# A change to a kernel

A Trainium2 kernel in raw Bass. Each change is traced through the code before it is run; then its result is given, and at the end why.

## The inputs

From the reference program:

~~~python
D_MODEL = 2048
BATCH = 1
SEQ = 256
DEPTH = 1
MIX_WIDTH = D_MODEL
DIFF_WIDTH = MIX_WIDTH // 2
MLA_WIDTH = MIX_WIDTH - DIFF_WIDTH
DH_DIFF = 64
DV_DIFF = 2 * DH_DIFF
H_DIFF = DIFF_WIDTH // DV_DIFF
QK_NOPE = 128
QK_ROPE = 64
QK_HEAD = QK_NOPE + QK_ROPE
V_MLA = 128
H_MLA = MLA_WIDTH // V_MLA
Q_LORA = 512
KV_LORA = 256
ROPE_THETA = 10000.0
D_FF = ((8 * D_MODEL + 3 * 256 - 1) // (3 * 256)) * 256
REL_BUCKETS = 32
REL_MAX_DIST = 128
Q_BLOCK = 128
EPS = 1e-6
Q_DIFF_COLS = H_DIFF * 2 * DH_DIFF
K_DIFF_COLS = H_DIFF * 2 * DH_DIFF
V_DIFF_COLS = H_DIFF * DV_DIFF
IN_COLS = Q_DIFF_COLS + K_DIFF_COLS + V_DIFF_COLS + Q_LORA + KV_LORA + QK_ROPE
N_MEM = 256
BRANCH_W = 1024
N_BRANCH = 3
CHUNK = 128
SG_GROUPS = 8
SG_GROUP_W = BRANCH_W // SG_GROUPS
SSM_GROUP_W = 16
SSM_GROUPS = BRANCH_W // SSM_GROUP_W
SSM_STATE = 64
XA_HEADS = 4
XA_HEAD_DIM = BRANCH_W // XA_HEADS
N_IN = 7 * BRANCH_W + N_BRANCH * D_MODEL
DT_MIN = 1e-3
DT_MAX = 1e-1
EIG_CLIP = 1e-4
def setup_inputs(seed=0):
    out = dict(first_inputs(seed))
    for name, value in second_inputs(seed + 1).items():
        if name != "x":
            out[name + "_2"] = value
    return out
def setup_inputs(seed=0):
    import zlib
    import numpy as np
    out = dict(_drawn_inputs(seed))
    spreads = {}
    factors = {'g_norm1': 8.0,
     'g_q_diff': 8.0,
     'g_k_diff': 8.0,
     'lambda_vecs': 8.0,
     'g_subln': 23.774,
     'g_q_a': 8.0,
     'g_kv_a': 8.0,
     'g_q_mla': 8.0,
     'g_k_mla': 8.0,
     'g_norm2': 7.068,
     'mem_norm_g_2': 41.711,
     'sg_ln_g_2': 42.456,
     'sg_ln_b_2': 64.0,
     'ssm_a_re_2': 64.0,
     'ssm_a_im_2': 26.352,
     'ssm_log_dt_2': 27.616,
     'ssm_b_re_2': 35.032,
     'ssm_b_im_2': 37.008,
     'ssm_c_re_2': 36.416,
     'ssm_c_im_2': 37.72,
     'glu_w_2': 27.0,
     'glu_b_2': 64.0,
     'pre_norm_g_2': 4.963,
     'post_norm_g_2': 8.0,
     'sg_w_2': 2.723,
     'sg_b_2': 8.0,
     'ssm_d_2': 8.0}
    for name, (base, spread) in spreads.items():
        noise = np.random.default_rng([zlib.crc32(name.encode()), seed]).standard_normal(out[name].shape)
        drawn = base * np.exp(spread * noise) if base else spread * noise
        out[name] = __import__('jax').numpy.asarray(drawn.astype(out[name].dtype))
    for name, factor in factors.items():
        out[name] = (out[name] * factor).astype(out[name].dtype)
    return out
~~~

## The kernel

This version passes the check below. Parts that the changes do not touch are left out, as marked.

~~~python
from contextlib import ExitStack, contextmanager
import numpy as np
import concourse.bass as bass
from concourse import mybir
F32 = mybir.dt.float32
F32R = mybir.dt.float32r
ALU = mybir.AluOpType
ACT = mybir.ActivationFunctionType
AXX = mybir.AxisListType.X
P = 128
SEQ = 256
TT = SEQ // P
D = 2048
KD = D // P
W = 512
# ... lines 16 to 19 left out
BW = 1024
IN2 = 7 * BW + 3 * D
SLOTS = 4
RING = 4
AW = 2 * W
LAMBDA_INIT = 0.2
# ... lines 26 to 40 left out
SMALL_DMAS = 8
S0 = "gggg"
# ... lines 43 to 46 left out
IN_ORDER = (6, 7, 0, 1, 2, 3, 4, 5)
G8 = "gggggggg"
B2 = "bbg" * 8
B7 = "gbgbgbgbgbgbgbg"
N0 = "gbgbgbgbgbgbgg"
D_EVEN = "gbgbgbgbgbgbgbgb"
D_FIRST = "ggggggggbbbbbbbb"
D_LATE = "ggggbbgbbgbbgbbg"
RING_AGAIN = (8, 9)
BY_RING = 7
QUARTERS = 4
TAU = 64
# ... lines 59 to 65 stand in the diff
          "a0", "a1", "a2", "a3", "read2", "x0", "x1", "x2", "x3", "read3", "y00", "y01", "y10", "y11", "b0", "b1", "b2", "b3",
          "m0", "m1", "m2", "m3", "m4", "m5", "m6", "m7"])
TILE = {name: k for k, name in enumerate(TILES)}
# ... lines 69 to 71 left out
class Place:
    SERIES = ("raw", "ring", "fold", "unit", "block", "chunk", "ada", "head", "norm", "tanh", "high", "link")
    def __init__(self, engine, name, link):
        self.engine, self.name, self.sem = engine, name, link
        self.n = dict.fromkeys(self.SERIES, 0)
        self.i, self.per = None, {}
    def at(self, series, ahead=0):
        v = self.n[series] + ahead
        return v if self.i is None or not self.per.get(series) else self.i * self.per[series] + v
    def step(self, series, k=1):
        self.n[series] += k
    def slot(self, series, slots):
        assert self.i is None or self.per.get(series, 0) % slots == 0
        return self.n[series] % slots
    def behind(self, start, u):
        return start + u - self.n["unit"]
    def landed(self):
        v = 16 * (self.n["raw"] // SLOTS + 1)
        return v if self.i is None else self.i * (16 * self.per["raw"] // SLOTS) + v
    def link(self, ins):
        ins.then_inc(self.sem, 1)
        self.step("link")
        self.engine.wait_ge(self.sem, self.at("link"))
    @contextmanager
    def loop(self, key, count, **per):
        if self.sem is not None:
            per["link"] = LINKS.get((self.name, key), 0)
        before = dict(self.n)
# ... lines 100 to 108 left out
def build(nc, t, out):
    ctx = ExitStack()
    with ctx:
        def sb(name, shape, dt=F32, stack=ctx):
            return stack.enter_context(nc.sbuf_tensor(name, shape, dt))
        def sem(name):
            return ctx.enter_context(nc.semaphore(name))
        sb("front", [P, 96])
        raw = sb("raw", [P, SLOTS, 2, W])
        w_hi = sb("w_hi", [P, SLOTS, 2, W], F32R)
        w_lo = sb("w_lo", [P, SLOTS, 2, W], F32R)
        x_hi = sb("x_hi", [P, KD, SEQ], F32R)
        x_lo = sb("x_lo", [P, KD, SEQ], F32R)
        kv_mem = sb("kv_mem", [P, 4096])
        mem_kT = kv_mem[:, 0:2048].rearrange("p (k t) -> p k t", t=SEQ)
        mem_v = kv_mem[:, 2048:4096].rearrange("p (a n) -> p a n", a=TT)
# ... lines 125 to 127 left out
        ident = sb("ident", [P, P])
# ... lines 129 to 133 left out
        mod_cols = sb("mod_cols", [P, 4, KD])
        comb = sb("comb", [P, 3, KD])
# ... lines 136 to 138 left out
        stats = sb("stats", [P, 12, TT])
        head_stats = sb("head_stats", [P, 64])
        lam = sb("lam", [P, 8])
# ... lines 142 to 152 left out
        def col(name, k=0, n=1):
            at = ROWS[name][0] + k
            return cols[:, at:at + n]
        with ExitStack() as ph:
# ... lines 157 to 164 stand in the diff
            lv_rows = sb("lv_rows", [P, 4, 64], stack=ph)
            rb_rows = sb("rb_rows", [32, HD], stack=ph)
            rb_wide = sb("rb_wide", [32, P], stack=ph)
            onehot = sb("onehot", [32, W], stack=ph)
            rb_line = sb("rb_line", [P, W], stack=ph)
# ... lines 170 to 234 left out
        wide_c = [prep[:, (4 + k) * BW:(5 + k) * BW] for k in range(2)]
        sgw = prep[:, BW:2 * BW].rearrange("p (g n) -> p g n", n=P)
# ... lines 237 to 239 left out
        psum = ctx.enter_context(nc.psum_tensor("psum", [P, 8, W], F32))
        line_dram = nc.dram_tensor("rel_line", (HD, P, W), F32, kind="Internal").ap()
        x1_dram = nc.dram_tensor("x1_kept", (P, TT * D), F32, kind="Internal").ap()
# ... lines 243 to 248 stand in the diff
        tile_free = [sem("tile0_free"), sem("tile1_free")]
        chunks_turned, chunks_high, chunks_taken = sem("chunks_turned"), sem("chunks_high"), sem("chunks_taken")
        ada_summed, ada_taken = sem("ada_summed"), sem("ada_taken")
        norm_asked, norm_given = sem("norm_asked"), sem("norm_given")
# ... lines 253 to 255 left out
        rows_in, mem_in, x_in, small_in, gate_b_in = (sem(n) for n in ("rows_in", "mem_in", "x_in", "small_in", "gate_b_in"))
        consts_set, c_tanh = sem("consts_set"), sem("c_tanh")
        mem_scaled, x_scaled, comb_set = sem("mem_scaled"), sem("x_scaled"), sem("comb_set")
        line_summed, line_set, line_out, bias_in = (sem(n) for n in ("line_summed", "line_set", "line_out", "bias_in"))
        heads_spread = sem("heads_spread")
        lam_dots, lam_exp = sem("lam_dots"), sem("lam_exp")
# ... lines 262 to 276 left out
        y_summed, y_squared, y_poly, y_tanh, y_set = (sem("y_" + n) for n in ("summed", "squared", "poly", "tanh", "set"))
# ... lines 278 to 282 left out
        def tok_view(x):
            return x.rearrange("(a p) n -> p a n", p=P)
        def pair(p):
            return psum[:, 2 * p:2 * p + 2, :]
        block = ctx.enter_context(nc.Block())
        @block.sync
        def _(sp):
            pl = Place(sp, "sp", None)
            views = {n: rows_view(t[n]) for n in (
                "w_ada", "w_in", "w_q_b", "w_kv_b", "w_out", "w_gate", "w_up", "w_down", "xa_wk", "xa_wv",
                "w_in_2", "glu_w", "w_branch", "w_out_2")}
            def walk(name, k, c, width=W):
# ... lines 295 to 300 stand in the diff
                    if kind == "b":
                        s = pl.slot("ring", RING)
                        sp.wait_ge(ring_used, pl.at("ring", 1))
                        sp.dma_start(ring[:, s, :], views["w_ada"][:, k, c:c + AW]).then_inc(ring_landed[s], 16)
                        pl.step("ring")
# ... lines 306 to 312 stand in the diff
                        pl.step("fold")
                    else:
                        name, k, c, width = next(src)
                        sp.dma_start(raw[:, s, :, 0:width], views[name][:, k:k + 2, bass.ds(c, width)]).then_inc(landed[s], 16)
                    pl.step("raw")
            def first_weights():
                for name, c in (("xa_wk", 0), ("xa_wv", 0), ("xa_wk", W), ("xa_wv", W)):
                    for k in range(0, KD, 2):
                        yield name, k, c, W
                for b in IN_ORDER:
# ... lines 323 to 333 stand in the diff
            load(A4)
            for b in range(3):
                load(C_Q[b], walk("w_q_b", 0, b * W, W))
            for b in range(4):
                load("g", walk("w_kv_b", 0, b * W, W))
            load(A8)
            for b in range(4):
                if b == 0:
                    load(D_FIRST[:8], walk("w_out", 0, 0, W))
                    sp.wait_ge(head_done, 2 + 16)
# ... lines 344 to 375 left out
            with pl.loop("w_out_2", 2, raw=16) as i:
                load(S0 + S0, walk("w_out_2", 0, i * 2 * W, W))
                load(S0 + S0, walk("w_out_2", 0, i * 2 * W + W, W))
            for a in range(TT):
                for h in range(2):
                    sp.wait_ge(out_set, 2 * a + h + 1)
                    sp.dma_start(tok_view(out)[:, a, h * BW:(h + 1) * BW], out_t[:, a, h * BW:(h + 1) * BW]).then_inc(stored, 16)
            sp.wait_ge(stored, 16 * 2 * TT)
        @block.tensor
# ... lines 385 to 391 stand in the diff
            pe.sem_inc(chunks_taken, 2)
            pe.sem_inc(ada_taken, 1)
            pe.sem_inc(head_done, 2)
            pe.sem_inc(tanh_used, 1)
            def turn(srcs, rows=P):
                bank = 4 + pl.slot("chunk", 2)
                pe.wait_ge(chunks_taken, pl.at("chunk", 1))
                for j, src in enumerate(srcs):
                    r = src.shape[0]
                    last = pe.transpose(psum[0:src.shape[1], bank, j * P:j * P + r], src, ident[0:r, 0:r])
                last.then_inc(chunks_turned, 1)
                pl.step("chunk")
            def turn_all(x, tiles):
                for k in range(0, tiles, 2):
                    turn([x[:, a, (k + j) * P:(k + j + 1) * P] for j in range(2) for a in range(TT)])
            def operand_ready():
                pe.wait_ge(chunks_taken, pl.at("chunk", 2))
            def banks_free():
                operand_ready()
                pe.wait_ge(pair_taken[0], (pl.n["block"] + 1) // 2 + 1)
                pe.wait_ge(pair_taken[1], pl.n["block"] // 2 + 1)
            state = {}
            def begin(hi, lo, tile, units, width=W):
                state.update(hi=hi, lo=lo, tile=tile, u=0, units=units, width=width)
            def multiply(seg):
                for kind in seg:
                    if kind != "g":
                        pl.step("fold")
                        pl.step("ring" if kind == "b" else "raw")
                        continue
                    pl.step("raw")
                    b, u, units, width = pl.slot("block", 2), state["u"], state["units"], state["width"]
                    if u == 0:
                        pe.wait_ge(pair_taken[b], pl.at("block", 0) // 2 + 1 if pl.i is None else taken_value(b))
                    pe.wait_ge(raw_used, pl.at("raw", SLOTS))
                    s = pl.slot("unit", SLOTS)
                    for a in range(TT):
                        for kk in range(2):
                            k = state["tile"] + 2 * u + kk
                            cut = slice(a * P, (a + 1) * P)
                            for n, (x, w) in enumerate(((state["hi"], w_hi), (state["lo"], w_hi), (state["hi"], w_lo))):
                                last = pe.matmul(pair(b)[:, a, 0:width], x[:, k, cut], w[:, s, kk, 0:width],
                                                 start=(u == 0 and kk == 0 and n == 0),
                                                 stop=(u == units - 1 and kk == 1 and n == 2))
                    last.then_inc(units_multiplied, 1)
                    pl.step("unit")
                    state["u"] += 1
                    if state["u"] == units:
                        pl.step("block")
            def taken_value(b):
                return pl.i * (pl.per["block"] // 2) + (pl.n["block"] // 2 + 1)
            def sum_ada():
                g = pl.n["ada"]
                if g < BY_RING:
                    pe.wait_ge(ring_used, RING + KD * (g + 1))
                elif g in RING_AGAIN:
                    pe.wait_ge(ring_used, RING + KD * (g + 1 - RING_AGAIN[0] + BY_RING))
                else:
                    pe.wait_ge(raw_used, pl.at("raw", SLOTS))
                pe.wait_ge(ada_taken, pl.at("ada", 1))
                at = sums_of(g)
                if g // 2 in (2, 5):
                    for j in range(2):
                        last = pe.matmul(psum[:, 6 + j, :], ones[:, :], at[:, j * W:(j + 1) * W], start=True, stop=True)
                else:
                    for j in range(8):
# ... lines 458 to 480 stand in the diff
                for u in range(8):
# ... lines 482 to 510 stand in the diff
                pe.wait_ge(chunks_taken, pl.at("chunk", 1))
                for j, k in enumerate((18, 8, 13, 20, 21)):
                    last = pe.transpose(psum[:, bank, j * 32:(j + 1) * 32], sm[:, k, :], ident[0:32, 0:32])
                last.then_inc(chunks_turned, 1)
                pl.step("chunk")
# ... lines 516 to 519 left out
            for n in range(1, 8):
                begin(x_hi, x_lo, 0, 8, in_width(IN_ORDER[n]))
                seg = B7 if n < 7 else G8
# ... lines 523 to 538 left out
            def turn_first():
                pe.wait_ge(ada_taken, pl.at("ada", 1))
                pe.wait_ge(chunks_taken, pl.at("chunk", 2))
# ... lines 542 to 546 left out
            def score_first():
                for s, bank in enumerate((0, 5)):
                    pe.wait_ge(head_taken, s + 1)
                    if s == 0:
                        pe.wait_ge(pair_taken[0], (pl.n["block"] + 1) // 2 + 1)
# ... lines 552 to 611 left out
            pe.wait_ge(pair_taken[0], (pl.n["block"] + 1) // 2 + 1)
            pe.wait_ge(chunks_taken, pl.at("chunk", 2))
            pe.wait_ge(head_max, 2)
            turn_diff(2)
            pe.wait_ge(pair_taken[1], pl.n["block"] // 2 + 1)
# ... lines 617 to 829 left out
            pe.wait_ge(chunks_taken, pl.at("chunk", 1))
# ... lines 831 to 847 left out
            pe.wait_ge(tile_free[0], TILE["B2"] // 2 + 1)
# ... lines 849 to 961 left out
        def _(act):
            pl = Place(act, "act", act_link)
            act.dma_start(ident[:, :], t["ident"]).then_inc(c_in, 16)
            for name, source in WIDE_ROWS.items():
# ... lines 966 to 973 stand in the diff
                        s, r = pl.slot("unit", SLOTS), pl.slot("raw", SLOTS)
                        act.wait_ge(landed[r], pl.landed())
                        act.wait_ge(units_multiplied, pl.at("unit", 1))
                        act.activation(w_hi[:, s, :, 0:width], raw[:, r, :, 0:width], ACT.Copy).then_inc(hi_ready, 1)
                        pl.step("unit")
                    pl.step("raw")
            def high(hi, scales=None, shifts=None, bank=None):
                c = pl.slot("chunk", 2)
                act.wait_ge(chunks_turned, pl.at("chunk", 1))
                if bank is None:
                    bank = 4 + c
                else:
                    act.wait_ge(chunks_taken, pl.at("chunk", 1))
                if scales is None:
                    src = psum[:, bank, :]
                else:
# ... lines 990 to 993 left out
                    src = turned[:, c, :]
                act.activation(hi, src.rearrange("p (k t) -> p k t", t=SEQ), ACT.Copy).then_inc(chunks_high, 1)
                pl.step("chunk")
            def high_all(hi, tiles, scale=None, shift=None):
                for k in range(0, tiles, 2):
                    high(hi[:, k:k + 2, :], scale and [scale(k), scale(k + 1)], shift and [shift(k), shift(k + 1)])
            def high_and_split(hi, kinds, scale=None, shift=None):
                for k in range(0, KD, 2):
                    high(hi[:, k:k + 2, :], scale and [scale(k), scale(k + 1)], shift and [shift(k), shift(k + 1)], 4 + k // 2 % 4)
                    split(kinds)
            def skip_chunks(n):
                pl.step("chunk", n)
            def all_multiplied():
                act.wait_ge(units_multiplied, pl.at("unit", SLOTS))
            def copy_out(dst, beyond, width=W):
                p = pl.slot("block", 2)
# ... lines 1010 to 1015 stand in the diff
            def tanh_out(dst, beyond):
                p = pl.slot("block", 2)
                act.wait_ge(units_multiplied, pl.at("unit", SLOTS - beyond))
                act.wait_ge(tanh_used, pl.at("tanh", 1))
                act.activation(dst, pair(p), ACT.Tanh, scale=0.5).then_inc(tanh_ready, 1)
                pl.step("tanh")
            def mean_square(x, junk, slot):
                for a in range(TT):
                    last = act.activation(junk[a], x[:, a, :], ACT.Square, accum_out=stats[:, slot, a:a + 1])
                    if a == 0:
                        pl.link(last)
                last.then_inc(norm_asked, 1)
# ... lines 1028 to 1077 stand in the diff
                return proj[:, :, b * W:b * W + in_width(b)]
            def evicted():
                act.wait_ge(pair_taken[0], taken_count(0))
                act.wait_ge(pair_taken[1], taken_count(1))
            def square_latent():
                for slot, lo, hi in ((3, 3072, 3584), (4, 3584, 3840)):
                    for a in range(TT):
                        last = act.activation(squares[:, a, 0:hi - lo], proj[:, a, lo:hi], ACT.Square, accum_out=stats[:, slot, a:a + 1])
# ... lines 1086 to 1088 left out
            def square_heads(a):
                act.activation(squares[:, a, :], proj[:, a, 0:D], ACT.Square).then_inc(qk_squared, 1)
            def high_latent(k):
                high(c_hi[:, k:k + 2, :], [col("g_q_a", k + j) if k < 4 else col("g_kv_a", k - 4 + j) for j in range(2)])
            def take_weights(s, dst, h):
                act.wait_ge(head_wT, h)
                act.activation(dst, psum[:, 4 * s, :], ACT.Copy).then_inc(head_wT_taken, 1)
            def begin_diff(ahead):
                for s in range(2):
# ... lines 1098 to 1100 left out
                    act.activation(stT[:, s, 0, SEQ:2 * SEQ], psum[:, bank, SEQ:2 * SEQ], ACT.Identity,
                                   scale=col("g_k_diff")).then_inc(head_taken, 1)
# ... lines 1103 to 1112 left out
            for n in range(1, 8):
                width = in_width(IN_ORDER[n])
# ... lines 1115 to 1142 left out
            def square_out():
                for s in range(2):
                    take_weights(s, stT[:, s, 1, :], pl.at("head", s + 1))
                for s in range(2):
                    act.wait_ge(head_out, pl.at("head", s + 1))
                    for a in range(TT):
                        last = act.activation(staged[:, s, 4 + a, :], psum[:, 4 * s + 3, a * P:(a + 1) * P], ACT.Square,
                                              scale=P ** -0.5, accum_out=stats[:, 5 + s, a:a + 1])
                    last.then_inc(norm_asked, 1)
            def high_diff(i):
                for s in range(2):
                    act.wait_ge(head_oT, pl.at("head", s + 1))
                    pl.link(act.activation(turned[:, s, 0:SEQ], psum[:, 4 * s + 3, 256:512], ACT.Identity, scale=comb[:, 2, 0:1]))
                    act.activation(x_hi[:, i * 2 + s:i * 2 + s + 1, :], turned[:, s, 0:SEQ].unsqueeze(1), ACT.Copy).then_inc(head_high, 1)
# ... lines 1157 to 1216 left out
            def high_mla(i):
                for s in range(2):
                    act.wait_ge(head_oT, pl.at("head", s + 1))
                    act.activation(x_hi[:, i * 2 + 8 + s:i * 2 + 9 + s, :], psum[:, 4 * s + 1, 256:512].unsqueeze(1),
                                   ACT.Copy).then_inc(head_high, 1)
# ... lines 1222 to 1242 left out
            for b in range(4):
                seg = D_FIRST if b == 0 else D_LATE if b == 2 else D_EVEN
# ... lines 1245 to 1256 left out
            def ffn_body(seg, at=None):
                split(seg + seg + S0)
                if at is not None:
                    high_hidden(at)
                    act.wait_ge(chunks_turned, pl.at("chunk", 0))
# ... lines 1262 to 1452 left out
            act.wait_ge(units_multiplied, first + BR0_END + SLOTS)
# ... lines 1454 to 1465 left out
            for k in range(4):
                act.activation(yb_hi[:, 2 * k:2 * k + 2, :], uT[:, 2 * k:2 * k + 2, :], ACT.Copy, scale=0.5).then_inc(yb_high, 1)
            up_to(204)
            branch_gate()
            for b in range(2):
                up_to(212 + 4 * b)
                act.wait_ge(glu_summed, b + 1)
                act.activation(th, th, ACT.Tanh, scale=0.5).then_inc(tanh_ready, 1)
# ... lines 1474 to 1476 left out
            act.wait_ge(units_multiplied, first + BR2_END + SLOTS)
# ... lines 1478 to 1480 left out
            act.wait_ge(units_multiplied, first + GLU_END + SLOTS)
# ... lines 1482 to 1491 left out
            for b in range(4):
                split("g" * max(0, first + min(F_END + 8 * b + 8 + LEAD, OUT_END) - pl.n["unit"]))
                p = pl.slot("block", 2)
                act.wait_ge(units_multiplied, first + F_END + 8 * b + 8 + SLOTS)
# ... lines 1496 to 1502 left out
        def _(dve):
            pl = Place(dve, "dve", dve_link)
            link = pl.link
            def work(seg, width=W):
                for kind in seg:
                    r = pl.slot("raw", SLOTS)
                    if kind == "g":
                        s = pl.slot("unit", SLOTS)
                        dve.wait_ge(hi_ready, pl.at("unit", 1))
                        dve.tensor_tensor(w_lo[:, s, :, 0:width], raw[:, r, :, 0:width], w_hi[:, s, :, 0:width].bitcast(F32),
                                          ALU.subtract).then_inc(raw_used, 1)
                        pl.step("unit")
                    else:
                        g, k = pl.n["fold"] // KD, pl.n["fold"] % KD
                        to, c = sums_of(g), c_act[:, 2, k:k + 1]
                        if kind == "b":
                            s = pl.slot("ring", RING)
                            src = ring[:, s, :]
                            dve.wait_ge(ring_landed[s], 16 * (pl.n["ring"] // RING + 1))
                            dve.wait_ge(ring_used, pl.at("ring", RING))
                            before = g - 1 if g < BY_RING else g
                        else:
                            src = raw[:, r, :, :].rearrange("p a n -> p (a n)")
                            dve.wait_ge(landed[r], pl.landed())
                            dve.wait_ge(raw_used, pl.at("raw", SLOTS))
                            before = g
                        if k:
                            last = dve.scalar_tensor_tensor(to, src, c, to, ALU.mult, ALU.add)
                        else:
                            if before > 0:
                                dve.wait_ge(ada_summed, before)
                            last = dve.tensor_scalar(to, src, c, None, ALU.mult)
                        pl.step("fold")
                        if kind == "b":
                            last.then_inc(ring_used, 1)
                            pl.step("ring")
                            continue
                        last.then_inc(raw_used, 1)
                    pl.step("raw")
            def take_ada(g):
                dve.wait_ge(ada_summed, g + 1)
                if g // 2 in (2, 5):
                    c = g % 2 * AW
                    row = gate_row[:, c:c + AW].rearrange("p (a n) -> p a n", a=2)
                    dve.tensor_tensor(row, psum[:, 6:8, :], row, ALU.add).then_inc(ada_taken, 1)
                else:
                    m, c = {0: 0, 1: 1, 3: 2, 4: 3}[g // 2], g % 2 * 8
                    dve.tensor_tensor(mod_cols[:, m, c:c + 8], psum[:, 6, 0:8], b_cols[:, 8 * g:8 * g + 8], ALU.add).then_inc(ada_taken, 1)
            def low(hi, lo, from_turned=False, bank=None):
                c = pl.slot("chunk", 2)
                src = turned[:, c, :] if from_turned else psum[:, 4 + c, :]
                dve.wait_ge(chunks_high, pl.at("high", 1))
                dve.tensor_tensor(lo, src.rearrange("p (k t) -> p k t", t=SEQ), hi.bitcast(F32), ALU.subtract).then_inc(chunks_taken, 1)
                pl.step("chunk")
                pl.step("high")
# ... lines 1558 to 1564 left out
            def plain(copies):
                c = pl.slot("chunk", 2)
                dve.wait_ge(chunks_turned, pl.at("chunk", 1))
                for dst, lo, n in copies:
                    last = dve.tensor_copy(dst, psum[:, 4 + c, lo:lo + n])
                last.then_inc(chunks_taken, 1)
                pl.step("chunk")
            plain([(col("c", 0, KD), 0, KD)])
            dve.wait_ge(c_tanh, 1)
# ... lines 1574 to 1612 stand in the diff
                cut = slice(64 * g, 64 * g + 64)
                dve.tensor_scalar(sm[:, 3, cut], sm[:, 2, cut], ldt[:, g:g + 1], None, ALU.mult)
                last = dve.tensor_scalar(sm[:, 4, cut], sm[:, 1, cut], ldt[:, g:g + 1], None, ALU.mult)
            link(last)
            link(dve.tensor_scalar(row(5), row(4), 1.0 / (2 * np.pi), ROUND, ALU.mult, ALU.add))
            link(dve.tensor_scalar(row(5), row(5), ROUND, None, ALU.subtract))
            link(dve.scalar_tensor_tensor(row(6), row(5), -TWO_PI[0], row(4), ALU.mult, ALU.add))
# ... lines 1620 to 1626 stand in the diff
            dve.scalar_tensor_tensor(row(12), row(7), 2.0, row(11), ALU.mult, ALU.mult)
            dve.scalar_tensor_tensor(row(13), row(7), 1.0, row(11), ALU.add, ALU.mult)
            link(dve.tensor_tensor(row(14), row(9), row(9), ALU.mult))
            link(dve.scalar_tensor_tensor(row(15), row(14), 2.0, row(13), ALU.mult, ALU.mult))
            dve.tensor_tensor(row(16), row(12), row(15), ALU.subtract)
# ... lines 1632 to 1639 left out
            link(dve.tensor_tensor(row(20), row(20), row(21), ALU.add))
            link(dve.tensor_tensor(row(20), row(20), row(22), ALU.mult))
            dve.tensor_tensor(row(21), row(17), row(2), ALU.mult)
# ... lines 1643 to 1652 stand in the diff
                for slot, lo, hi in ((3, 3072, 3584), (4, 3584, 3840)):
                    for a in range(TT):
                        last = dve.tensor_scalar(proj[:, a, lo:hi], proj[:, a, lo:hi], stats[:, slot, a:a + 1], None, ALU.mult)
# ... lines 1656 to 1664 left out
            def stage_diff(i, s, ahead=0):
                dve.wait_ge(norm_given, heads_given + i + ahead + 1)
                if i + ahead:
                    dve.wait_ge(head_turned, 2 * (i + ahead - 1) + s + 1)
                for n in range(2):
                    h = 2 * (i + ahead) + s
                    src = proj[:, :, 1024 * n + P * h:1024 * n + P * (h + 1)].rearrange("p a (c d) -> p a c d", c=2)
# ... lines 1672 to 1685 left out
            for n in range(1, 8):
                seg, width = B7 if n < 7 else G8, in_width(IN_ORDER[n])
                if n == 1:
                    work(seg[:4])
                    c = pl.slot("chunk", 2)
                    dve.wait_ge(chunks_turned, pl.at("chunk", 1))
                    dve.tensor_copy(ssm_cols[:, :, :].rearrange("p k j -> p (k j)"), psum[:, 4 + c, 0:160]).then_inc(chunks_taken, 1)
# ... lines 1693 to 1732 left out
            def take_out(s, h, from_turned, dst, src):
                dve.wait_ge(head_high, h)
                dve.tensor_tensor(dst, src.unsqueeze(1), from_turned, ALU.subtract).then_inc(head_done, 1)
# ... lines 1736 to 1749 left out
            def scale_diff():
                for s in range(2):
                    dve.wait_ge(norm_given, pl.at("norm", s + 1))
# ... lines 1753 to 1832 left out
            dve.wait_ge(norm_given, pl.at("norm", 2))
# ... lines 1834 to 1908 left out
            for b in range(4):
                seg = D_FIRST if b == 0 else D_LATE if b == 2 else D_EVEN
# ... lines 1911 to 2411 left out
        def _(pool):
# ... lines 2413 to 2417 left out
            for name, (at, n) in ROWS.items():
                if name in WIDE_ROWS:
                    continue
                src = t[lines.get(name, name)]
# ... lines 2422 to 2599 left out
~~~

## The check

Each version is built for the chip and then run in the instruction-level simulator with its race detector on. The run must end, and the outputs must be finite and agree with the reference within bounds. A version can fail by a data race, a semaphore race, a deadlock, NaN or inf, wrong values, a read of memory that it has not written, or a refusal by the build. The simulator fills memory that was never written with NaN and refuses most reads of bytes that still belong to an earlier tile. The race detector takes semaphore waits and drains, with what follows from them, as order. Queue order serves between TensorE's matmuls and transposes, except in the row-tile case below; on another engine it does not order a compute instruction's write after an earlier compute instruction's read, whatever the distance. It also counts as data races, when nothing orders them, two engines on one PSUM bank and 32-partition quadrant, reads included; two matmuls from different row tiles of one tiling mode into one bank and quadrant; and two Pool instructions in which different Q7 cores both read or both write the same 16 partitions, the cores being counted from each operand's start partition. A wait on an engine's compute instruction covers its earlier compute instructions. Most reads of SBUF or PSUM bytes last written under another tensor's name are refused, padding included.

## Change 1, to the kernel above

~~~diff
--- before.py
+++ after.py
@@ -59,7 +59,10 @@
 PHASE_BLOCKS = SEQ // TAU
 LEAD = 4
 DOWN2 = 40
-DOWN1_END = 32 + 64 + 10 + 32 + 6 * 16 + 4 * 12
+MEM_UNITS = 4 * (D // 2 // P)
+MEM_ORDER = "bbbbbbbb" + "gggg" + "bbbbbbbb" + "bbg" * 24 + "gggg" + "bbbb"
+MEM_SUMS = {8: 0, 16: 1, 22: 2, 28: 3}
+DOWN1_END = 64 + 10 + 32 + 6 * 16 + 4 * 12
 XG_END, BR0_END, BR2_END, GLU_END, F_END, OUT_END = 112, 160, 208, 216, 264, 296
 TILES = (["bx0", "bx1", "bx2", "bx3", "B0", "B1", "B2", "B3", "C0", "C1", "C2", "C3", "G0", "G1", "z0", "z1", "z2", "z3",
           "read0", "q0", "q1", "s0", "w0", "s1", "q2", "o0", "w1", "s2", "q3", "o1", "w2", "s3", "o2", "w3", "o3", "read1",
@@ -157,8 +160,8 @@
             x_tok = sb("x_tok", [P, TT, D], stack=ph)
             m_tok = sb("m_tok", [P, TT, D], stack=ph)
             ring = sb("ring", [P, RING, AW], stack=ph)
-            k_tok = sb("k_tok", [P, TT, BW], stack=ph)
-            junk0 = sb("junk0", [P, D], stack=ph)
+            mem_T = sb("mem_T", [P, KD, SEQ], stack=ph)
+            k_tok = m_tok[:, 0, :].rearrange("p (a n) -> p a n", a=TT)
             acc_b = sb("acc_b", [P, AW], stack=ph)
             b_rows = sb("b_rows", [96, P], stack=ph)
             v_rows = sb("v_rows", [NROWS, P], stack=ph)
@@ -243,6 +246,7 @@
         landed = [sem(f"landed{i}") for i in range(SLOTS)]
         ring_landed = [sem(f"ring_landed{i}") for i in range(RING)]
         ring_used = sem("ring_used")
+        mem_used = sem("mem_used")
         raw_used, hi_ready, units_multiplied = sem("raw_used"), sem("hi_ready"), sem("units_multiplied")
         pair_taken = [sem("pair0_taken"), sem("pair1_taken")]
         tile_full, tile_high = sem("tile_full"), sem("tile_high")
@@ -295,6 +299,16 @@
                 while True:
                     yield name, k, c, width
                     k += 2
+            def load_mem(seg, src):
+                for kind in seg:
+                    if kind == "b":
+                        load("b")
+                        continue
+                    s = pl.slot("raw", SLOTS)
+                    sp.wait_ge(mem_used, pl.at("raw", 1))
+                    name, k, c, width = next(src)
+                    sp.dma_start(raw[:, s, :, :], views[name][:, k:k + 2, c:c + width]).then_inc(landed[s], 16)
+                    pl.step("raw")
             def load(seg, src=None):
                 for kind in seg:
                     k, c = pl.n["fold"] % KD, pl.n["fold"] // KD * AW
@@ -306,7 +320,10 @@
                         pl.step("fold")
                         continue
                     s = pl.slot("raw", SLOTS)
-                    sp.wait_ge(raw_used, pl.at("raw", 1))
+                    if pl.i is None and pl.n["raw"] < MEM_UNITS + SLOTS:
+                        sp.wait_ge(mem_used, pl.at("raw", 1))
+                    else:
+                        sp.wait_ge(raw_used, pl.at("raw", 1))
                     if kind == "a":
                         sp.dma_start(raw[:, s, :, :].rearrange("p a n -> p (a n)"),
                                      views["w_ada"][:, k, c:c + AW]).then_inc(landed[s], 16)
@@ -323,11 +340,8 @@
                     for k in range(0, KD, 2):
                         yield "w_in", k, b * W, in_width(b)
             ahead = first_weights()
-            load("bbbbgggg", ahead)
-            load("b" * KD)
-            for m in range(3):
-                load(B2, ahead)
-            load(G8 + N0, ahead)
+            load_mem(MEM_ORDER, ahead)
+            load(N0, ahead)
             for b in range(1, 6):
                 load(B7, ahead)
             load("gbgbgb" + "g" * 9, ahead)
@@ -385,7 +399,8 @@
         def _(pe):
             pl = Place(pe, "pe", None)
             pe.sem_inc(units_multiplied, SLOTS)
-            pe.sem_inc(raw_used, SLOTS)
+            pe.sem_inc(raw_used, SLOTS + MEM_UNITS)
+            pe.sem_inc(mem_used, SLOTS)
             pe.sem_inc(ring_used, RING)
             pe.sem_inc(pair_taken[0], 1)
             pe.sem_inc(pair_taken[1], 1)
@@ -458,23 +473,40 @@
                         last = pe.matmul(psum[:, 6, j:j + 1], at[:, j * P:(j + 1) * P], ones[:, 0:1], start=True, stop=True)
                 last.then_inc(ada_summed, 1)
                 pl.step("ada")
+            def turn_chunk(x, before, u, ready=None):
+                if u >= 4:
+                    pe.wait_ge(chunks_taken, 2 + before + u - 3)
+                if ready:
+                    ready(u)
+                for j in range(2):
+                    for a in range(TT):
+                        last = pe.transpose(psum[:, 4 + u % 4, (2 * j + a) * P:(2 * j + a + 1) * P],
+                                            x[:, a, (2 * u + j) * P:(2 * u + j + 1) * P], ident[:, :])
+                last.then_inc(chunks_turned, 1)
+                pl.step("chunk")
+            def multiply_mem(units):
+                for _ in range(units):
+                    n = pl.n["raw"]
+                    u, b, r = n % 8, pl.slot("block", 2), pl.slot("raw", SLOTS)
+                    if u == 0:
+                        pe.wait_ge(pair_taken[b], pl.n["block"] // 2 + 1)
+                    pe.wait_ge(landed[r], pl.landed())
+                    for a in range(TT):
+                        for kk in range(2):
+                            last = pe.matmul(pair(b)[:, a, :], mem_T[:, 2 * u + kk, a * P:(a + 1) * P], raw[:, r, kk, :],
+                                             start=(u == 0 and kk == 0), stop=(u == 7 and kk == 1))
+                    last.then_inc(mem_used, 1)
+                    pl.step("raw")
+                    if u == 7:
+                        pl.step("block")
+                    if n + 1 in MEM_SUMS and MEM_SUMS[n + 1] < 3:
+                        sum_ada()
             def turn_and_multiply(x, kinds, ready=None, between=None):
                 before = pl.n["chunk"]
                 operand_ready()
                 pe.wait_ge(ada_taken, pl.at("ada", 1))
-                def turn_chunk(u):
-                    if u >= 4:
-                        pe.wait_ge(chunks_taken, 2 + before + u - 3)
-                    if ready:
-                        ready(u)
-                    for j in range(2):
-                        for a in range(TT):
-                            last = pe.transpose(psum[:, 4 + u % 4, (2 * j + a) * P:(2 * j + a + 1) * P],
-                                                x[:, a, (2 * u + j) * P:(2 * u + j + 1) * P], ident[:, :])
-                    last.then_inc(chunks_turned, 1)
-                    pl.step("chunk")
                 for u in range(4):
-                    turn_chunk(u)
+                    turn_chunk(x, before, u, ready)
                 if between:
                     between()
                 begin(x_hi, x_lo, 0, 8)
@@ -482,29 +514,32 @@
                     pe.wait_ge(chunks_taken, 2 + before + u + 1)
                     multiply(kinds[u] if isinstance(kinds, list) else kinds)
                     if u + 4 < 8:
-                        turn_chunk(u + 4)
+                        turn_chunk(x, before, u + 4, ready)
             pe.wait_ge(c_in, 16 * 2)
             turn([v_rows[0:KD, :]])
             pe.wait_ge(consts_set, 3)
             pe.wait_ge(rows_in, 16 * ROW_DMAS)
             pe.wait_ge(wide_rows_in, 16 * len(WIDE_ROWS))
             turn([b_rows[:, :], v_rows[:, :]])
+            pe.wait_ge(mem_in, 16)
+            operand_ready()
+            before_mem = pl.n["chunk"]
+            for u in range(4):
+                turn_chunk(m_tok, before_mem, u)
+            for u in range(8):
+                pe.wait_ge(chunks_taken, 2 + before_mem + u + 1)
+                multiply_mem(1)
+                if u + 4 < 8:
+                    turn_chunk(m_tok, before_mem, u + 4)
             pe.wait_ge(small_in, 16 * SMALL_DMAS)
             pe.wait_ge(heads_spread, 1)
             pe.matmul(psum[:, 7, :], rb_wide[:, :], onehot[:, :], start=True, stop=True).then_inc(line_summed, 1)
-            multiply("b" * KD)
-            pe.wait_ge(mem_scaled, 2)
-            turn_all(m_tok, KD)
+            multiply_mem(20)
+            multiply(MEM_ORDER.replace("g", ""))
             sum_ada()
-            operand_ready()
-            for m in range(3):
-                begin(x_hi, x_lo, 0, 8)
-                multiply(B2)
-                sum_ada()
-            begin(x_hi, x_lo, 0, 8)
-            multiply(G8[:4])
+            pe.wait_ge(line_set, 1)
             pe.wait_ge(x_scaled, 2)
-            turn_and_multiply(x_tok, ["gb"] * 6 + ["g"] * 2, between=lambda: multiply(G8[4:]))
+            turn_and_multiply(x_tok, ["gb"] * 6 + ["g"] * 2, between=lambda: multiply_mem(4))
             def turn_steps():
                 pe.wait_ge(steps_set, 1)
                 bank = 4 + pl.slot("chunk", 2)
@@ -966,8 +1001,9 @@
                 at, n = ROWS[name]
                 act.dma_start(v_rows[at:at + n, :], t[source].rearrange("(k n) -> k n", n=P)).then_inc(
                     c_in if name == "c" else wide_rows_in, 16)
+                if name == "c":
+                    act.dma_start(m_tok[:, :, :], tok_view(t["mem_2"])).then_inc(mem_in, 16)
             act.dma_start(b_rows[:, :], t["b_ada"].rearrange("(k n) -> k n", n=P)).then_inc(wide_rows_in, 16)
-            act.dma_start(m_tok[:, :, :], tok_view(t["mem_2"])).then_inc(mem_in, 16)
             def split(seg, width=W):
                 for kind in seg:
                     if kind == "g":
@@ -1010,6 +1046,13 @@
                 act.wait_ge(units_multiplied, pl.at("unit", SLOTS - beyond))
                 act.activation(dst, pair(p)[:, :, 0:width], ACT.Copy).then_inc(pair_taken[p], 1)
                 pl.step("block")
+            def copy_mem(dst, block):
+                p = pl.slot("block", 2)
+                act.wait_ge(mem_used, SLOTS + 8 * (block + 1))
+                for a in range(TT):
+                    last = act.activation(dst[:, a, :], pair(p)[:, a, :], ACT.Copy, scale=stats[:, 0, a:a + 1])
+                last.then_inc(pair_taken[p], 1)
+                pl.step("block")
             def taken_count(p):
                 n = pl.n["block"]
                 return (n + 1 - p) // 2 + 1
@@ -1028,50 +1071,46 @@
                 pl.step("norm")
             act.wait_ge(chunks_taken, 2 + 1)
             act.activation(c_act[:, 0, :], col("c", 0, KD), ACT.Tanh, scale=0.5).then_inc(c_tanh, 1)
+            skip_chunks(2)
+            act.wait_ge(chunks_taken, 2 + 2)
+            for u in range(8):
+                act.wait_ge(chunks_turned, pl.at("chunk", 1))
+                for j in range(2):
+                    last = act.activation(mem_T[:, 2 * u + j, :], psum[:, 4 + u % 4, j * SEQ:(j + 1) * SEQ], ACT.Identity,
+                                          scale=col("mem_g", 2 * u + j))
+                last.then_inc(chunks_taken, 1)
+                pl.step("chunk")
+                if u == 0:
+                    act.dma_start(x_tok[:, :, :], tok_view(t["x"])).then_inc(x_in, 16)
             act.wait_ge(mem_in, 16)
-            mean_square(m_tok, [junk0[:, :], junk0[:, :]], 0)
-            act.dma_start(x_tok[:, :, :], tok_view(t["x"])).then_inc(x_in, 16)
-            act.wait_ge(norm_given, 1)
-            for a in range(TT):
-                act.activation(m_tok[:, a, :], m_tok[:, a, :], ACT.Copy, scale=stats[:, 0, a:a + 1]).then_inc(mem_scaled, 1)
+            spread = x_hi[:, :, :].rearrange("p (a k) t -> p a (k t)", a=TT)
+            squared = [spread[:, a, :] for a in range(TT)]
+            mean_square(m_tok, squared, 0)
             act.wait_ge(small_in, 16 * SMALL_DMAS)
             act.activation(ldt[:, :], ldt[:, :], ACT.Exp).then_inc(dt_ready, 1)
-            skip_chunks(2)
-            act.wait_ge(chunks_taken, 2 + 2)
-            high_all(x_hi, KD, lambda k: col("mem_g", k))
             act.wait_ge(x_in, 16)
             act.wait_ge(norm_asked, 1)
-            mean_square(x_tok, [junk0[:, :], junk0[:, :]], 1)
-            split(S0)
+            mean_square(x_tok, squared, 1)
             act.wait_ge(lam_dots, 1)
             act.activation(lam[:, 2:4], lam[:, 0:2], ACT.Exp).then_inc(lam_exp, 1)
             act.wait_ge(norm_given, 2)
             for a in range(TT):
                 act.activation(x_tok[:, a, :], x_tok[:, a, :], ACT.Copy, scale=stats[:, 1, a:a + 1]).then_inc(x_scaled, 1)
-            split(S0 + S0)
-            copy_out(k_tok[:, :, 0:W], 4)
-            split(S0 + S0)
-            copy_out(mem_v[:, :, 0:W], 4)
-            split(S0 + S0)
-            copy_out(k_tok[:, :, W:2 * W], 4)
-            split(S0)
+            copy_mem(k_tok[:, :, 0:W], 0)
             act.wait_ge(angles_set, 1)
             act.activation(sm[:, 7, :], sm[:, 3, :], ACT.Tanh, scale=0.5)
             act.activation(sm[:, 8, :], sm[:, 6, :], ACT.Sin)
             act.activation(sm[:, 9, :], sm[:, 6, :], ACT.Sin, scale=0.5).then_inc(sines_set, 1)
+            copy_mem(mem_v[:, :, 0:W], 1)
+            copy_mem(k_tok[:, :, W:2 * W], 2)
+            pl.step("raw", MEM_UNITS)
             act.wait_ge(comb_set, 1)
-            xa_end = pl.n["unit"] + SLOTS
-            split("ggg")
-            act.wait_ge(units_multiplied, xa_end)
             for k in range(0, KD, 2):
                 high(x_hi[:, k:k + 2, :], [comb[:, 0, k + j:k + j + 1] for j in range(2)], [mod_cols[:, 0, k + j:k + j + 1] for j in range(2)],
                      4 + k // 2 % 4)
-                if k == 0:
-                    split("g")
-                elif k == 4:
-                    copy_out(mem_v[:, :, W:2 * W], 4)
-                elif k > 4:
-                    split("g" if k < 14 else "")
+                split("g" if k < 12 else "gg" if k == 12 else "")
+                if k == 6:
+                    copy_mem(mem_v[:, :, W:2 * W], 3)
             skip_chunks(1 + 4)
             act.wait_ge(chunks_taken, pl.at("chunk", -3))
             def cols_of(b):
@@ -1574,39 +1613,21 @@
             dve.wait_ge(chunks_taken, pl.at("chunk", 2))
             link(dve.scalar_tensor_tensor(c_act[:, 1, :], c_act[:, 0, :], 1.0, col("c", 0, KD), ALU.add, ALU.mult))
             link(dve.tensor_scalar(c_act[:, 2, :], c_act[:, 1, :], 0.5, None, ALU.mult))
-            work("bbbb")
+            work("b" * 6)
             plain([(b_cols[:, :], 0, 96), (cols[:, KD:], P + KD, NROWS - KD)])
             dve.wait_ge(chunks_taken, pl.at("chunk", 2))
             link(dve.tensor_scalar(comb[:, 2, 0:1], col("g_subln"), 1.0 - LAMBDA_INIT, None, ALU.mult))
-            work("bbbb")
-            dve.wait_ge(line_summed, 1)
-            dve.tensor_copy(rb_line[:, :], psum[:, 7, :]).then_inc(line_set, 1)
+            pl.step("chunk", 8)
+            work("b" * 4)
+            dve.wait_ge(small_in, 16 * SMALL_DMAS)
             lv = lv_rows[:, :, :].rearrange("p (a b) n -> p a b n", b=2)
             link(dve.tensor_tensor(lv[:, :, 0, :], lv[:, :, 0, :], lv[:, :, 1, :], ALU.mult))
             dve.tensor_reduce(lam[:, 0:2], lv[:, :, 0, :], AXX, ALU.add).then_inc(lam_dots, 1)
             def row(k):
                 return sm[:, k, :]
-            for k in range(0, KD, 2):
-                work("b")
-                low(x_hi[:, k:k + 2, :], x_lo[:, k:k + 2, :], True)
-            work("bbg" * 2)
-            take_ada(0)
+            work("b" * 6)
             pl.step("norm", 2)
-            work("bbg" * 6)
-            work("bbg" * 2)
-            take_ada(1)
-            pl.step("block", 4)
-            dve.wait_ge(lam_exp, 1)
-            link(dve.tensor_tensor(lam[:, 4:5], lam[:, 2:3], lam[:, 3:4], ALU.subtract))
-            link(dve.tensor_scalar(lam[:, 5:6], lam[:, 4:5], LAMBDA_INIT, -1.0, ALU.add, ALU.mult))
-            work("bbg" * 6)
-            work("bbg" * 2)
-            take_ada(2)
-            work("bbg" * 6)
-            work(S0)
-            take_ada(3)
-            dve.wait_ge(ada_taken, 1 + 4)
-            dve.scalar_tensor_tensor(comb[:, 0, :], mod_cols[:, 1, :], 1.0, col("g_norm1", 0, KD), ALU.add, ALU.mult).then_inc(comb_set, 1)
+            work("b" * 4)
             dve.wait_ge(dt_ready, 1)
             link(dve.tensor_scalar(row(2), row(0), -1e-4, None, ALU.min))
             for g in range(2):
@@ -1620,7 +1641,16 @@
             link(dve.scalar_tensor_tensor(row(6), row(5), -TWO_PI[1], row(6), ALU.mult, ALU.add))
             link(dve.scalar_tensor_tensor(row(6), row(5), -TWO_PI[2], row(6), ALU.mult, ALU.add))
             dve.tensor_scalar(row(6), row(6), 3.1415925, -3.1415925, ALU.min, ALU.max).then_inc(angles_set, 1)
-            work(S0)
+            work("b" * 4)
+            take_ada(0)
+            dve.wait_ge(line_summed, 1)
+            dve.tensor_copy(rb_line[:, :], psum[:, 7, :]).then_inc(line_set, 1)
+            work("b" * 4)
+            dve.wait_ge(lam_exp, 1)
+            link(dve.tensor_tensor(lam[:, 4:5], lam[:, 2:3], lam[:, 3:4], ALU.subtract))
+            link(dve.tensor_scalar(lam[:, 5:6], lam[:, 4:5], LAMBDA_INIT, -1.0, ALU.add, ALU.mult))
+            work("b" * 8)
+            take_ada(1)
             dve.wait_ge(sines_set, 1)
             link(dve.tensor_scalar(row(10), row(7), -1.0, 1.0, ALU.mult, ALU.add))
             link(dve.reciprocal(row(11), row(10)))
@@ -1643,10 +1673,18 @@
             link(dve.tensor_tensor(row(23), row(16), row(1), ALU.mult))
             link(dve.tensor_tensor(row(21), row(21), row(23), ALU.subtract))
             dve.tensor_tensor(row(21), row(21), row(22), ALU.mult).then_inc(steps_set, 1)
-            work("ggg")
+            work("b" * 16)
+            take_ada(2)
+            work("b" * 12)
+            pl.step("block", 4)
+            pl.step("raw", MEM_UNITS)
+            work("bb")
+            take_ada(3)
+            dve.wait_ge(ada_taken, 1 + 4)
+            dve.scalar_tensor_tensor(comb[:, 0, :], mod_cols[:, 1, :], 1.0, col("g_norm1", 0, KD), ALU.add, ALU.mult).then_inc(comb_set, 1)
             for k in range(0, KD, 2):
                 low(x_hi[:, k:k + 2, :], x_lo[:, k:k + 2, :], True)
-                work({2: "b", 4: "b", 12: "g", 14: ""}.get(k, "gb"))
+                work({0: "bg", 2: "bg", 12: "gg", 14: "bb"}.get(k, "gb"))
             dve.wait_ge(gate_b_in, 16)
             def scale_latent():
                 dve.wait_ge(norm_given, pl.at("norm", 2))
~~~

### Trace

1. The diff, in order.
   - Constants: `MEM_UNITS`=4*8=32, `MEM_ORDER`, `MEM_SUMS`; `DOWN1_END` loses 32.
   - SBUF: `k_tok` and `junk0` go, `mem_T` comes, and `k_tok` becomes a view of `m_tok[:, 0, :]`. New semaphore `mem_used`.
   - SP: `load_mem`, a `mem_used` branch in `load`, a new load order.
   - PE: new initial values, `turn_chunk` hoisted, `multiply_mem`, a `line_set` wait.
   - ACT: earlier `m_tok` DMA, `copy_mem`, eviction into `mem_T`, squares into `x_hi`, fewer `split` calls.
   - DVE: the memory `low` calls go; folds, `take_ada` and the `sm` chain are reordered.

2. Space. `k_tok` was 2*1024*4=8192 bytes and `junk0` 2048*4=8192. `mem_T` is 16*256*4=16384. The net is zero.

3. Operand legality and values. The new matmul takes `mem_T` and `raw`, both F32, with 128 stationary columns and 512 moving columns, one bank per output. Tokens land on partitions, so `scale=stats[:, 0, a:a + 1]` is per token, and `mem_g` is applied earlier per feature. RMS scaling commutes with the product. Start and stop fall at u=0, kk=0 and u=7, kk=1, one group per bank. The values hold.

4. Are the raw slots safe? SP waits `mem_used >= n+1`, initially 4, so unit n needs units 0..n-4 multiplied. Unit 0 needs 1; unit 31 needs 32, or 28 units done. Ordinary raws 32..35 need 33..36, or 29..32 done. Raw 36 needs `raw_used >= 37`, and `raw_used` starts at 4+32=36, so one `work` is required. PE's first ordinary unit steps raw to 33 and waits 37. ACT and DVE both step raw by 32. PE waits `landed[r]` before reading. These counts agree.

5. Chunk counts. Two chunks precede; `operand_ready` waits 4. Memory chunk u uses bank 4+u%4. ACT first waits `chunks_taken >= 4`, so its increments cannot replace DVE's two. PE unit u waits 2+2+u+1, 5 to 12, and only ACT supplies these. Turning chunk 4 waits 5, meaning bank 4 was read. Both ACT and DVE reach chunk 10. Neither ACT nor DVE counts `high` for these chunks, so the later low/high pairing is intact. The `x_tok` chunk 10 uses `turned` slot 0 under a wait for 11, which covers chunk 8.

6. Bank 6 and bank 7. `sum_ada(0)` writes bank 6 after unit 7, which waited for all eight evictions. The line matmul writes bank 7 afterwards. DVE reads bank 7 and increments `line_set`; PE now waits on that before turning x chunk 3 into bank 7. Each later `sum_ada` waits for `ada_taken`, and `turn_and_multiply` waits for value 5 before touching bank 6. No engine pair meets there.

7. Can the interleaved ring and memory loads deadlock? DVE stops at `take_ada(0)` after 6+4+6+4+4=24 folds. SP can have loaded 28 b's, hence 4+(28-16)/2=10 memory units; PE needs 8. At `take_ada(1)` there are 36 folds, so 40 b's and 4+12=16 units; PE needs exactly 16. At `take_ada(2)` there are 52 folds, 56 b's and 24 units; 22 are needed. The final sum needs 28 units and 64 folds; SP supplies 64 b's before its last `gggg`. DVE then needs folds 64 and 65, loadable once 28 units are done.

8. In the other direction, PE stopped after 8 units lets SP reach unit 11, with 34 b's passed; `sum_ada(0)` needs 16. After 16 units it passes 50 and needs 32. After 22 it passes 62 and needs 48. Fold 32 waits `ada_summed` 1, fold 48 waits 2, fold 64 waits 3; all precede the take that needs them. No cycle appears.

9. ACT in that stretch. Does `sines_set` close a loop? `copy_mem(...,0)` needs `mem_used` 12 and `angles_set`, which DVE gives before `take_ada(0)`. Block 2 waits `pair_taken[0] >= 2` and block 3 waits `pair_taken[1] >= 2`. Those come from copies 0 and 1, whose waits need only 8 and 16 units plus the angles. The x block waits `pair_taken[0] >= 3`, given by copy 2. Copy 3, at k=6, waits 36, and PE ran units 28..31 in `between`. The loop is open.

10. First x block. ACT splits six single g's and then two, 8 in all. DVE has bg, bg, four gb, gg, bb: 8 g's and 8 b's, so folds reach 66+8=74, the same as SP's 68+6 and PE's 68+6. SP's b index 73 needs 70 folds, reached at k=6. Raw 39 needs `raw_used` 40, four g's done, also at k=6. ACT's unit 7 needs unit 3 multiplied, which needs only low 3 and g3.

11. Squares in `x_hi`. The view is [P, 2, 2048], written by ACT. Between the two mean squares stands `norm_asked >= 1`, so the repeated write is ordered. The first `high` write follows `norm_given >= 2`. The removed `xa_end` wait guarded PE reads of memory operands in `x_hi`; PE no longer reads any there before `high`.

12. `k_tok` over `m_tok`. Its first write waits `mem_used >= 12`, which follows the last transpose, chunk 7 being turned after unit 3. ACT's own squares read `m_tok` earlier, closed by `norm_asked >= 1`. The stats are covered by `norm_given >= 2`. The second copy writes disjoint columns. The Trainium skill's page "VectorE: DVE Perf Modes" warns that the DRAIN after each op does not make a same-engine read-after-write safe; here semaphores stand between, so the warning does not bite.

13. Could a later tensor over the phase bytes overwrite `k_tok` before PE turns it? The allocations and the turning lines are left out. DVE takes the step chunk during n=1, and five chunks are skipped by ACT. The printed lines show no write into that view before then. The lifetime of the new address remains the open risk.

14. Moved reads. DVE now waits `small_in` itself before `lv_rows`. `sm` and `ldt` follow `dt_ready`, which ACT gives after `small_in`. `x_tok` is read after `x_in`, and its in-place scaling follows `norm_given` 2. `mem_in` guards PE and ACT. DVE's `lam` work follows `lam_exp`.

15. Absolute unit counts. `DOWN1_END` loses exactly the 32 units that left the `units_multiplied` series, and 32%4=0 keeps the slots in phase. Four blocks are still stepped on all three engines.

16. Weighing. No printed line leads to a failure. The riskiest new access is the `k_tok` write into `m_tok`, closed by `act.wait_ge(mem_used, SLOTS + 8 * (block + 1))` and the `norm_asked` wait. The tightest count is 16 loaded units at the second sum, which suffices. The forecast is a pass, with doubt left on the hidden overlays.

Verdict before the run: it passes the check (chance of passing: 79 in 100).

### Result

The version deadlocked.

~~~text
DeadlockException: Deadlock detected!
simulate(): machine quiescent with 40 timeline(s) still parked — deadlock:
  core 0 I-11975: parked on SemWait { wait: SyncWait { sync_type: semaphore, id: 100, ant_name: Some("landed0"), wait_mode: sem_ge_imm, wait_value: Some(368), wait_reg: None }, receive_overhead_ns: 4 }
  core 0 I-15100: parked on SemWait { wait: SyncWait { sync_type: semaphore, id: 104, ant_name: Some("ring_landed0"), wait_mode: sem_ge_imm, wait_value: Some(464), wait_reg: None }, receive_overhead_ns: 11 }
  core 0 I-18100: parked on SemWait { wait: SyncWait { sync_type: semaphore, id: 124, ant_name: Some("norm_asked"), wait_mode: sem_ge_imm, wait_value: Some(5), wait_reg: None }, receive_overhead_ns: 8 }
  core 0 I-3179: parked on SemWait { wait: SyncWait { sync_type: semaphore, id: 110, ant_name: Some("raw_used"), wait_mode: sem_ge_imm, wait_value: Some(89), wait_reg: None }, receive_overhead_ns: 29 }
~~~

## Trying a fix

SP is parked on raw_used >= 89, before raw 88. DVE waits ring_landed0 >= 464, ring load 112; ACT waits landed0 >= 368, raw 88. SP loads 68+6+35+3=112 ring pieces through "gbgbgb"; load 112 lies beyond the raws it still owes. DVE has 66 folds before the x chunks and 8 in them, 74, then 42 in six B7, 116. The old code had 64+6=70. In the sixth B7 DVE has used raws up to 83, so raw_used is 36+52=88. The new dict passed to work sets this off: step 10 matched DVE to SP's 74, but SP must stay four ring slots ahead. The chunks must hold four folds, early enough for SP to reach raw 39. PE's MEM_ORDER.replace count carries the same surplus, so it is mended too.

~~~diff
--- before.py
+++ after.py
@@ -536,5 +536,5 @@
             pe.matmul(psum[:, 7, :], rb_wide[:, :], onehot[:, :], start=True, stop=True).then_inc(line_summed, 1)
             multiply_mem(20)
-            multiply(MEM_ORDER.replace("g", ""))
+            multiply("b" * (4 * KD))
             sum_ada()
             pe.wait_ge(line_set, 1)
@@ -1685,5 +1685,5 @@
             for k in range(0, KD, 2):
                 low(x_hi[:, k:k + 2, :], x_lo[:, k:k + 2, :], True)
-                work({0: "bg", 2: "bg", 12: "gg", 14: "bb"}.get(k, "gb"))
+                work({0: "bg", 2: "bg", 8: "g", 10: "g", 12: "gg", 14: ""}.get(k, "gb"))
             dve.wait_ge(gate_b_in, 16)
             def scale_latent():
~~~

DVE now enters n=1 with 70 folds and 40 raws, and ends the six B7 at 112, exactly what SP loads. Within the x chunks, 70 folds are reached at k=6, which frees loads 71 to 73 and so raws 36 to 39; the g positions stay as they were. PE's printed waits do not read its fold count. The remaining risk is a second fault behind the deadlock, chiefly the lifetime of k_tok under left-out overlays. Chance of passing: 77 in 100.

The patched version deadlocked.

~~~text
DeadlockException: Deadlock detected!
simulate(): machine quiescent with 46 timeline(s) still parked — deadlock:
  core 0 I-12297: parked on SemWait { wait: SyncWait { sync_type: semaphore, id: 102, ant_name: Some("landed2"), wait_mode: sem_ge_imm, wait_value: Some(512), wait_reg: None }, receive_overhead_ns: 4 }
  core 0 I-15589: parked on SemWait { wait: SyncWait { sync_type: semaphore, id: 111, ant_name: Some("hi_ready"), wait_mode: sem_ge_imm, wait_value: Some(79), wait_reg: None }, receive_overhead_ns: 7 }
  core 0 I-15591: parked on DeviceAcquire { device: Engine { engine: DVE, component: WAIT_STAGE }, role: OTHER, parts: DeviceParts { mask: 65535, mode: 0 } }
  core 0 I-15593: parked on DeviceAcquire { device: Engine { engine: DVE, component: WAIT_STAGE }, role: OTHER, parts: DeviceParts { mask: 65535, mode: 0 } }
[cut]
~~~

### A second try, on top of the first

The first fault is gone: DVE no longer waits for a missing ring piece, and the run goes on into a second one. The message is cut, so SP's own wait is not shown. ACT waits landed2 >= 512, raw 126, and DVE waits hi_ready >= 79, its unit 78. The old order ended G8 with four raws beyond the 32 memory units; MEM_ORDER plus load(N0, ahead) drops them. SP loads 32+8+40+12=92 raws for the memory and w_in, while the consumers take 32+8+56=96. Unit 78 at raw 126 leaves likely 16 "a" raws, then 10 for w_q_b and w_kv_b. With D_FIRST[:8] SP reaches 92+16+10+8=126 raws, indices 0 to 125. The four missing w_in units must be loaded before N0, as formerly.

~~~diff
--- before.py
+++ after.py
@@ -342,5 +342,5 @@
             ahead = first_weights()
             load_mem(MEM_ORDER, ahead)
-            load(N0, ahead)
+            load(S0 + N0, ahead)
             for b in range(1, 6):
                 load(B7, ahead)
~~~

SP now loads 32+4+8+40+12=96 raws and still 112 ring pieces, as the consumers take them. Raws 32 to 35 wait on mem_used 33 to 36, given by multiply_mem(4). Raws 36 and 37 need g's 32 and 33, used by k=2, so ring loads 68 and 69 arrive for k=4 and k=6. From n=1 the order equals the old one. What remains is a value or overlay fault in later, left-out lines, chiefly around k_tok. Chance of passing: 80 in 100.

The patched version passed the check.

The last run confirms both repairs together: the first removed the ring surplus and laid bare the short raw count, and `load(S0 + N0, ahead)` supplies it. The patch cures the fault and gives up nothing of the change. It was not run on a chip. The tensor engine's `multiply` hunk was tested by no run alone and is not proven needed. The 16 "a" raws were guessed from left-out lines. The first try tied ring loads 71 to 73 to 70 folds; only load 73 needs 70, while load 71 needs 68 and load 72 needs 69.

## Why change 1 failed

The rule comes from code and messages: a wait whose increment stands behind the waiter never ends, and neither does a wait for a load that nobody has issued yet when its issuer waits for later work. Before the change, the last four g's of `G8` in `load(G8 + N0, ahead)` and the vector engine's 64+6 folds kept both streams balanced. A chip would hang too; the Trainium skill's page "Debugging Trainium Hangs" names unsatisfiable waits.

The trace in hindsight. Step 10 went wrong. It found "folds reach 66+8=74, the same as SP's 68+6 and PE's 68+6" and took equality at that point as proof. The closing `load("gbgbgb" + "g" * 9, ahead)` has 3 b's where the consumers' sixth `B7` has 7, so the sum had to be carried to the end of the `for n in range(1, 8)` loop.

The same step saw 8 raws on each side, and no step totalled them over `w_in`. The removed lines showed the lead: `load(G8 + N0, ahead)` brought the sync engine to 44 raws where the consumers had 40. The tensor engine's surplus fed no printed wait of that engine; the patched version removes it all the same. The orders checked in steps 7 and 8 hold, but end before either fault. Step 9 is wrong in one detail that feeds neither fault: `copy_mem(k_tok[:, :, 0:W], 0)` stands before the wait for `angles_set` and does not need it; only the later copies do. Step 16's "No printed line leads to a failure" is false, since both totals can be counted from printed lines.

To carry over. When a change regroups the loads and uses of a shared ring, total each kind on producer and consumer up to the point where the prefetch lead closes. Equal counts at an intermediate boundary can be the fault when the producer is meant to be ahead there.
